# A change to a kernel

A Trainium2 kernel in Tile. Each change is traced through the code before it is run; then its result is given, and at the end why.

## The inputs

From the reference program:

~~~python
D_MODEL = 1024
BATCH = 1
SEQ = 256
DEPTH = 2
N_MIXERS = 2
N_SSM_LAYERS = (DEPTH + 1) // 2
N_ATT_LAYERS = DEPTH // 2
SSM_WIDTH = D_MODEL // 2
SSM_CH = 16
SSM_GROUPS = SSM_WIDTH // SSM_CH
SSM_STATE = 64
DT_MIN, DT_MAX = 1e-3, 1e-1
HEAD_DIM = 64
N_HEADS = D_MODEL // HEAD_DIM
N_KV_HEADS = N_HEADS // 4
KV_GROUP = N_HEADS // N_KV_HEADS
IDX_HEADS = max(4, D_MODEL // 128)
IDX_DIM = 64
TOPK_MAX = 256
Q_BLOCK = 128
ROPE_THETA = 10000.0
ATT_SPLITS = (N_HEADS * HEAD_DIM, N_KV_HEADS * HEAD_DIM, N_KV_HEADS * HEAD_DIM,
              IDX_HEADS * IDX_DIM, IDX_DIM, IDX_HEADS)
ATT_IN_COLS = sum(ATT_SPLITS)
D_FF = 4 * D_MODEL
NORM_EPS = 1e-6
DEPTH_2 = 1
SSD_EXPAND = 2
D_INNER = SSD_EXPAND * D_MODEL
SSD_HEAD_DIM = 64
SSD_HEADS = D_INNER // SSD_HEAD_DIM
SSD_GROUPS = 8
D_STATE = 128
SSD_CONV = 4
SSD_CHUNK = 128
SSD_CONV_DIM = D_INNER + 2 * SSD_GROUPS * D_STATE
SSD_NORM_GROUP = D_INNER // SSD_GROUPS
ATTN_WINDOWS = (128, 512, 2048)
ATTN_BLOCK = 128
def setup_inputs(seed=0):
    out = dict(first_inputs(seed))
    for name, value in second_inputs(seed + 1).items():
        if name != "x":
            out[name + "_2"] = value
    return out
def setup_inputs(seed=0):
    import zlib
    import numpy as np
    out = dict(_drawn_inputs(seed))
    spreads = {}
    factors = {'ssm_lam_re': 49.958,
     'norm1_g_2': 2.832,
     'ssd_conv_b_2': 8.0,
     'd_skip_2': 21.654,
     'ssd_norm_g_2': 4.318,
     'q_norm_g_2': 8.0,
     'k_norm_g_2': 8.0,
     'norm2_g_2': 3.214,
     'ffn_conv_b_2': 8.0}
    for name, (base, spread) in spreads.items():
        noise = np.random.default_rng([zlib.crc32(name.encode()), seed]).standard_normal(out[name].shape)
        drawn = base * np.exp(spread * noise) if base else spread * noise
        out[name] = __import__('jax').numpy.asarray(drawn.astype(out[name].dtype))
    for name, factor in factors.items():
        out[name] = (out[name] * factor).astype(out[name].dtype)
    return out
~~~

## The kernel

This version passes the check below. Parts that the changes do not touch are left out, as marked.

~~~python
import heapq
import math
from contextlib import ExitStack
import numpy as np
import concourse.bass as bass
import concourse.tile as tile
from concourse import mybir
from concourse._compat import with_exitstack
F32 = mybir.dt.float32
F32R = mybir.dt.float32r
I32 = mybir.dt.int32
BF16 = mybir.dt.bfloat16
AF = mybir.ActivationFunctionType
OP = mybir.AluOpType
AX = mybir.AxisListType
PSUM = bass.MemoryType.PSUM
T = 256
DM = 1024
KD = DM // 128
FF = 4096
WU = 1024
MAGIC = 12582912.0
NEG = -1e30
TAKEN = -3e38
EPS = 1e-6
# ... lines 26 to 28 left out
def kernel_body(ctx: ExitStack, tc: tile.TileContext, d: dict, out: bass.AP, stages=None):
# ... lines 30 to 32 left out
    const = ctx.enter_context(tc.tile_pool(name="const", bufs=1))
    act_p = ctx.enter_context(tc.tile_pool(name="acts", bufs=1))
    nrm_p = ctx.enter_context(tc.tile_pool(name="nrm", bufs=2))
    sm_p = ctx.enter_context(tc.tile_pool(name="sm", bufs=4))
    raw_p = ctx.enter_context(tc.tile_pool(name="raw", bufs=4))
    w_p = ctx.enter_context(tc.tile_pool(name="w", bufs=8))
    ps_mm = ctx.enter_context(tc.tile_pool(name="ps_mm", bufs=4, space=PSUM))
    ps_acc = ctx.enter_context(tc.tile_pool(name="ps_acc", bufs=2, space=PSUM))
    ident = const.tile([128, 128], F32, name="ident")
    load(ident, d["c_ident"])
    x = act_p.tile([128, 2, DM], F32, name="x")
    def load_x():
        for h in range(2):
            load(x[:, h, :], d["x"][0, h * 128:(h + 1) * 128, :])
    mhalf = const.tile([128, 8], F32, name="mhalf")
    dve.memset(mhalf, -0.5)
    xTh = act_p.tile([128, 2, KD, 128], F32R, name="xTh")
    xTl = act_p.tile([128, 2, KD, 128], F32R, name="xTl")
    HS = (slice(0, 128), slice(128, 256))
    def mm_tile():
        return ps_mm.tile([128, 512], F32, tag="mm", name="mm")
    def acc_tile():
        return ps_acc.tile([128, 1024], F32, tag="acc", name="acc")
# ... lines 56 to 58 left out
        def __init__(self, due, fn):
            self.due, self.fn, self.done = due, fn, False
        def run(self):
            if not self.done:
                self.done = True
                self.fn()
    def after(delay, fn):
        it = Later(clock[0] + delay, fn)
        clock[1] += 1
        heapq.heappush(pend, (it.due, clock[1], it))
        return it
    def tick(us):
        clock[0] += us
        while pend and pend[0][0] <= clock[0]:
            heapq.heappop(pend)[2].run()
    def need(*items):
        for it in items:
            while it is not None and not it.done:
                due, _, nx = heapq.heappop(pend)
                clock[0] = max(clock[0], due)
                nx.run()
    def split(hi, lo, src):
        act.copy(hi, src)
        dve.tensor_tensor(lo, src, hi.bitcast(F32), OP.subtract)
# ... lines 83 to 85 left out
    def room():
        wide = extra_w["pool"] is not None and stream["units"][stream["sent"]][3] in WIDE
        for p in (extra_w, base_w) if wide else (base_w,):
            if p["n"] < p["cap"]:
                return p
        return None
    def send():
        unit = stream["units"][stream["sent"]]
        src, home = unit[0], room()
# ... lines 95 to 101 left out
        raw = raw_p.tile([128, WU], F32, tag="raw", name="raw")
        hi = wp.tile([128, WU], F32R, tag="wh", name="wh")
        lo = wp.tile([128, WU], F32R, tag="wl", name="wl")
# ... lines 105 to 107 left out
    def pump():
        while stream["sent"] < len(stream["units"]) and room() is not None:
            send()
    def planned(w, r0, nr, c0, ncol):
        per = WU // ncol
        for k in range(0, nr, per):
            m = min(per, nr - k)
            yield k, m, w[(r0 + k) * 128:(r0 + k + m) * 128, c0:c0 + ncol].rearrange("(k p) n -> p k n", p=128)
    def plan(w, r0, nr, c0, ncol):
        stage = stream["stage"]
        stream["plan"].append((id(w), r0, nr, c0, ncol))
        for k, m, src in planned(w, r0, nr, c0, ncol):
            stream["units"].append([src, None, None, stage, None])
# ... lines 121 to 124 left out
        per = WU // ncol
# ... lines 126 to 135 left out
    def consumed(last):
        if last:
            stream["units"][stream["done"]][4]["n"] -= 1
            stream["done"] += 1
            pump()
    def half(t, k, h):
        return t[k][:, HS[h]] if isinstance(t, list) else t[:, h, k, :]
    def tok_mms(dst, aTh, aTl, h, units, k0=0, first=True, last=True, final=None):
        n = units[0][1].shape[1]
        cuts = [(a, min(n, a + 512)) for a in range(0, n, 512)]
        for i, (k, wh, wl, end) in enumerate(units):
            for m, (lhs, rhs) in enumerate(((aTh, wh), (aTh, wl), (aTl, wh))):
                for a, b in cuts:
                    pe.matmul(dst[:, a:b], half(lhs, k0 + k, h), rhs[:, a:b],
                              start=first and i == 0 and m == 0, stop=last and i == len(units) - 1 and m == 2)
            if (h == 1) if final is None else final:
                consumed(end)
            tick(n * 0.00127)
    def feat_mms(dst, aTh, aTl, units, c0, final=False):
        for i, (k, wh, wl, end) in enumerate(units):
            for m, (lhs, rhs) in enumerate(((wh, aTh), (wh, aTl), (wl, aTh))):
                pe.matmul(dst.rearrange("p (h t) -> p h t", h=2), lhs[:, c0:c0 + 128], rhs[:, :, k, :],
                          start=i == 0 and m == 0, stop=i == len(units) - 1 and m == 2)
            if final:
                consumed(end)
            tick(0.327)
    def gain_rows(src):
        g = nrm_p.tile([128, DM], F32, tag="gain", name="gain", bufs=2)
        load(g, src.partition_broadcast(128))
        return g
    HALVES = (slice(0, 512), slice(512, 1024))
    def row_rstd(src):
        ss = sm_p.tile([128, 3], F32, tag="ss", name="ss")
        junk = nrm_p.tile([128, 512], BF16, tag="junk", name="junk", bufs=1)
        for i, cs in enumerate(HALVES):
            act.activation(junk, src[:, cs], AF.Square, accum_out=ss[:, i:i + 1])
        dve.tensor_scalar(ss[:, 2:3], ss[:, 0:1], 1.0 / DM, EPS, OP.mult, OP.add)
        dve.scalar_tensor_tensor(ss[:, 2:3], ss[:, 1:2], 1.0 / DM, ss[:, 2:3], OP.mult, OP.add)
        r = sm_p.tile([128, 1], F32, tag="rstd", name="rstd")
        pool.tensor_tensor(r, ss[:, 2:3], mhalf[:, 0:1], OP.pow)
        return r
    def transposes(src, n=4):
        tp = mm_tile()
        for j in range(n):
            pe.transpose(tp[:, j * 128:(j + 1) * 128], src[:, j * 128:(j + 1) * 128], ident)
        clock[0] += 0.11 * n
        return tp
    def to_T(hi, lo, src, h, nk, plain=None):
        for a in range(0, nk, 4):
            tv = transposes(src[:, a * 128:(a + 4) * 128]).rearrange("p (k t) -> p k t", t=128)
            if plain is not None:
                act.copy(plain[a // 4][:, :, HS[h]], tv)
            else:
                split(hi[:, h, a:a + 4, :], lo[:, h, a:a + 4, :], tv)
    def pre_norm(h, gain, delay, plain=None):
        r = row_rstd(x[:, h, :])
        xs = nrm_p.tile([128, DM], F32, tag="xs", name="xs")
        for cs in HALVES:
            dve.scalar_tensor_tensor(xs[:, cs], x[:, h, cs], r, gain[:, cs], OP.mult, OP.mult)
        xready[h] = after(delay, lambda: to_T(xTh, xTl, xs, h, KD, plain))
    xready = [None, None]
    def post_norm(h, acc, gain):
        r = row_rstd(acc)
        t = nrm_p.tile([128, DM], F32, tag="xs", name="pn_t")
        for cs in HALVES:
            dve.scalar_tensor_tensor(t[:, cs], acc[:, cs], r, gain[:, cs], OP.mult, OP.mult)
            dve.tensor_tensor(x[:, h, cs], x[:, h, cs], t[:, cs], OP.add)
    def add_x(h, acc, scale=None):
        for cs in HALVES:
            if scale is None:
                dve.tensor_tensor(x[:, h, cs], x[:, h, cs], acc[:, cs], OP.add)
            else:
                dve.scalar_tensor_tensor(x[:, h, cs], acc[:, cs], scale, x[:, h, cs], OP.mult, OP.add)
    def relu2(mp, ps):
        r = mp.tile([128, 512], F32, tag="relu", name="relu")
        act.activation(r, ps, AF.Relu)
        dve.tensor_tensor(r, r, ps, OP.mult)
        return r
    EARLY = 2
    NC = FF // 512
    def mlp_plan(i):
        w1, w2 = W["mlp_w1"][i], W["mlp_w2"][i]
        for c in range(EARLY):
            plan(w1, 0, KD, c * 512, 512)
        for c in range(EARLY, NC):
            plan(w1, 0, KD, c * 512, 512)
            plan(w2, (c - EARLY) * 4, 4, 0, DM)
        plan(w2, (NC - EARLY) * 4, 4 * EARLY, 0, DM)
    def mlp(i, fin, hook):
        w1, w2 = W["mlp_w1"][i], W["mlp_w2"][i]
        acc = [acc_tile() for _ in range(2)]
        with tc.tile_pool(name=f"mlp{i}", bufs=2) as mp:
            def hid_tiles():
                return [mp.tile([128, 2, 4, 128], F32R, tag=t, name=t, bufs=3) for t in ("hh", "hl")]
# ... lines 230 to 262 left out
    def s5(hook):
        w_in, w_glu, w_out = d["ssm_w_in"][0], d["ssm_w_glu"][0], d["ssm_w_out"][0]
        NS = 16
        base_w["cap"] = 3
        st = ExitStack()
        pp = st.enter_context(tc.tile_pool(name="s5", bufs=1))
        rp = st.enter_context(tc.tile_pool(name="s5r", bufs=3))
        cosT = [pp.tile([128, 2, T], F32, name=f"cos{i}") for i in range(8)]
        sinT = [pp.tile([128, 2, T], F32, name=f"sin{i}") for i in range(8)]
        BT = pp.tile([128, 2, 4, 128], F32, name="BT")
        CT = pp.tile([128, 2, NS, 32], F32, name="CT")
        u = pp.tile([128, 4, T], F32, name="u")
        par = pp.tile([128, 52], F32, name="par")
        def wslot(tag):
            return w_p.tile([128, WU], F32, tag=tag, name="slot_" + tag)
        prow = sinT[7].rearrange("p e t -> p (e t)")[:16, :384].rearrange("p (j q) -> p j q", j=3)
        ldt = pp.tile([16, 2], F32, name="ldt")
        drow = pp.tile([4, 128], F32, name="drow")
        iota = pp.tile([128, T], F32, name="iota")
# ... lines 282 to 295 left out
        win = []
        for k in range(0, KD, 2):
            t = raw_p.tile([128, WU], F32, tag="raw", name="win")
# ... lines 299 to 301 left out
        halfpi = pp.tile([128, 1], F32, name="halfpi")
# ... lines 303 to 306 left out
        dve.tensor_copy(prow[:, 2, :].rearrange("s (e p) -> s e p", e=2), ldt[:, :, None].to_broadcast([16, 2, 64]))
        tp = mm_tile()
        for j in range(3):
            pe.transpose(tp[:, j * 16:(j + 1) * 16], prow[:, j, :], ident[:16, :16])
        pe.transpose(tp[:, 48:52], drow, ident[:4, :4])
        dve.tensor_copy(par, tp[:, :52])
        lr, li, ld, dsk = par[:, 0:16], par[:, 16:32], par[:, 32:48], par[:, 48:52]
        xTf = [wslot("wh").rearrange("p (k t) -> p k t", t=T), wslot("wl").rearrange("p (k t) -> p k t", t=T)]
        for h in range(2):
            pre_norm(h, g0, 0.0, xTf)
        need(*xready)
        def project(f):
            ps = mm_tile()
            for e in range(2):
                for k in range(KD):
                    pe.matmul(ps[:, e * T:(e + 1) * T], win[k][:, (f + e) * 128:(f + e + 1) * 128],
                              xTf[k // 4][:, k % 4, :], start=k == 0, stop=k == KD - 1)
            act.copy(u[:, f:f + 2], ps.rearrange("p (b t) -> p b t", t=T))
        def turn_C():
            for c in range(2):
                tp = mm_tile()
                for f4 in range(4):
                    pe.transpose(tp[:, f4 * 128:(f4 + 1) * 128], cnat[:, c, f4].rearrange("p e q -> p (e q)"), ident)
                tv = tp.rearrange("p (s e c) -> p s e c", e=2, c=16)
                for e in range(2):
                    es = slice(e * 64, (e + 1) * 64)
                    act.activation(CT[es, c, :, e * 16:(e + 1) * 16], tv[es, :, e, :], AF.Identity, scale=(1.0, -1.0)[c])
        project(0)
        sc = {}
        def s16(nm, dt=F32):
            if nm not in sc:
                sc[nm] = pp.tile([128, NS], dt, name="s_" + nm)
            return sc[nm]
        def exp_small(dst, src, nm):
            k, r, q, ki = s16("ek" + nm), s16("er" + nm), s16("eq" + nm), s16("ei" + nm, I32)
            dve.tensor_scalar(r, src, -86.0, 88.0, OP.max, OP.min)
            dve.tensor_scalar(k, r, 1.0 / math.log(2.0), MAGIC, OP.mult, OP.add)
            dve.tensor_scalar(k, k, -MAGIC, None, OP.add)
            l1 = 0.693359375
            dve.scalar_tensor_tensor(r, k, -l1, r, OP.mult, OP.add)
            dve.scalar_tensor_tensor(r, k, -(math.log(2.0) - l1), r, OP.mult, OP.add)
            dve.tensor_scalar(ki, k, 127.0, 8388608.0, OP.add, OP.mult)
            dve.tensor_scalar(q, r, 1.0 / 5040.0, None, OP.mult)
            for c in (720.0, 120.0, 24.0, 6.0, 2.0, 1.0):
                dve.scalar_tensor_tensor(q, q, 1.0 / c, r, OP.add, OP.mult)
            dve.scalar_tensor_tensor(dst, q, 1.0, ki.bitcast(F32), OP.add, OP.mult)
        mag, dt, th, lrd = s16("mag"), s16("dt"), s16("th"), s16("lrd")
# ... lines 354 to 361 left out
        for c in (c1, c2, c3):
            dve.scalar_tensor_tensor(th, q, -c, th, OP.mult, OP.add)
        f, fh, fln = s16("f"), s16("fh"), s16("fln")
        dve.tensor_scalar(f, th, 1.0 / (2 * math.pi), None, OP.mult)
        M2 = 1.5 * 2.0 ** 11
        dve.tensor_scalar(fh, f, M2, None, OP.add)
        dve.tensor_scalar(fh, fh, -M2, None, OP.add)
        dve.tensor_tensor(fln, fh, f, OP.subtract)
        S2 = 2 * math.pi * (1 - 2.0 ** -22)
        cs1, sn1, fc = s16("cs1"), s16("sn1"), s16("fc")
        dve.tensor_scalar(fc, f, 0.5, -0.5, OP.min, OP.max)
        act.activation(sn1, fc, AF.Sin, scale=S2)
        act.activation(fc, fc, AF.Abs)
        act.activation(cs1, fc, AF.Sin, scale=-S2, bias=halfpi)
        dve.tensor_tensor(lrd, lr, dt, OP.mult)
        exp_small(mag, lrd, "b")
        nr, ni, den, fr, fi, tmp = (s16(n) for n in ("nr", "ni", "den", "fr", "fi", "tmp"))
        dve.tensor_tensor(nr, mag, cs1, OP.mult)
        dve.tensor_scalar(nr, nr, -1.0, None, OP.add)
        dve.tensor_tensor(ni, mag, sn1, OP.mult)
        dve.tensor_tensor(den, lr, lr, OP.mult)
        dve.tensor_tensor(tmp, li, li, OP.mult)
# ... lines 384 to 395 left out
        for c in range(2):
            dve.tensor_tensor(b1, bnat[:, c], frb, OP.mult)
            dve.tensor_tensor(b2, bnat[:, 1 - c], fib, OP.mult)
            for e in range(2):
                es = slice(e * 64, (e + 1) * 64)
                dve.tensor_tensor(bpad[es, c, :, e, :], b1[es], b2[es], OP.subtract if c == 0 else OP.add)
        for c in range(2):
            tp = mm_tile()
            for f4 in range(4):
                pe.transpose(tp[:, f4 * 128:(f4 + 1) * 128],
                             bpad[:, c, f4 * 4:(f4 + 1) * 4].rearrange("p s e c -> p (s e c)"), ident)
            act.copy(BT[:, c], tp.rearrange("p (f q) -> p f q", q=128))
        def cols(i):
            a, s4 = divmod(i, 4)
            return [(2 * a + e) * 4 + s4 for e in range(2)]
        bus = {}
        def drive(i):
            a, s4 = divmod(i, 4)
            bu = bus[i] = acc_tile().rearrange("p (c f t) -> p c f t", c=2, f=2)
            qs = slice(s4 * 32, s4 * 32 + 32)
            for c in range(2):
                for e in range(2):
                    pe.matmul(bu[:, c, e, :], BT[qs, c, 2 * a + e, :], u[qs, 2 * a + e, :],
                              start=True, stop=True, tile_position=(s4 * 32, 0))
        drive(0)
        project(2)
        drive(1)
        turn_C()
        big = pp.tile([128, 1], F32, name="big")
        dve.memset(big, MAGIC)
        def table(i):
            A, K = cosT[i], sinT[i]
            L = rp.tile([128, 2, T], F32, tag="tab", name="tab", bufs=2)
            for e, sn in enumerate(cols(i)):
                act.activation(A[:, e], iota, AF.Identity, scale=fh[:, sn:sn + 1])
                act.activation(K[:, e], iota, AF.Identity, scale=f[:, sn:sn + 1], bias=big)
                act.activation(L[:, e], iota, AF.Identity, scale=fln[:, sn:sn + 1])
            dve.scalar_tensor_tensor(K, K, -MAGIC, A, OP.add, OP.subtract)
            dve.tensor_tensor(K, K, L, OP.add)
            dve.tensor_scalar(K, K, 0.5, -0.5, OP.min, OP.max)
            act.activation(A, K, AF.Abs)
            act.activation(sinT[i], K, AF.Sin, scale=-S2)
            act.activation(cosT[i], A, AF.Sin, scale=-S2, bias=halfpi)
        AHEAD = 3
        for i in range(AHEAD):
            table(i)
        def slots(w, n, ncol):
            o = []
            m = WU // ncol
            for k in range(0, n, m):
                t = wslot(("wh", "wl")[(k // m) % 2])
                load(t.rearrange("p (k n) -> p k n", n=ncol),
                     w[k * 128:(k + m) * 128, :].rearrange("(k p) n -> p k n", p=128))
                o += [t[:, j * ncol:(j + 1) * ncol] for j in range(m)]
            return o
        wg = slots(w_glu, 4, 512)
        wo = slots(w_out, 4, DM)
        hook()
        yps, prods = {}, {}
        def turn_in(i):
            bu, cs, sn = bus.pop(i), cosT[i], sinT[i]
            t1, t2, z1, z2, p3, p4 = prods[i] = [
                rp.tile([128, 2, T], F32, tag=f"r{n}", name=f"r{n}", bufs=2 if n in (2, 3) else 3) for n in range(6)]
            dve.tensor_tensor(t1, bu[:, 0], cs, OP.mult)
            dve.tensor_tensor(t2, bu[:, 1], sn, OP.mult)
            pool.tensor_tensor(t1, t1, t2, OP.add)
            dve.tensor_tensor(p3, bu[:, 1], cs, OP.mult)
            dve.tensor_tensor(p4, bu[:, 0], sn, OP.mult)
            pool.tensor_tensor(p3, p3, p4, OP.subtract)
        def turn_out(i):
            cs, sn = cosT[i], sinT[i]
            t1, t2, z1, z2, p3, p4 = prods[i]
            for z, t in ((z1, t1), (z2, p3)):
                for e, cn in enumerate(cols(i)):
                    dve.tensor_tensor_scan(z[:, e], mag[:, cn:cn + 1].to_broadcast([128, T]), t[:, e], 0.0,
                                           OP.mult, OP.add)
            dve.tensor_tensor(t1, z1, cs, OP.mult)
            dve.scalar_tensor_tensor(t2, z2, -1.0, sn, OP.mult, OP.mult)
            dve.tensor_tensor(p3, z1, sn, OP.mult)
            dve.tensor_tensor(p4, z2, cs, OP.mult)
            prods[i] = ((0, t1), (0, t2), (1, p3), (1, p4))
        def emit_y(i):
            a, s4 = divmod(i, 4)
            if s4 == 0:
                yps[a] = [mm_tile() for _ in range(2)]
            qs = slice(s4 * 32, s4 * 32 + 32)
            for e, cn in enumerate(cols(i)):
                for n, (c, pr) in enumerate(prods[i]):
                    pe.matmul(yps[a][e][qs, :T], CT[:, c, cn, :], pr[:, e, :], start=n == 0, stop=n == 3,
                              tile_position=(0, s4 * 32))
            if s4 == 3:
                for e in range(2):
                    f4 = 2 * a + e
                    dve.scalar_tensor_tensor(u[:, f4], u[:, f4], dsk[:, f4:f4 + 1], yps[a][e][:, :T], OP.mult, OP.add)
        def gelu(a):
            for e in range(2):
                act.activation(u[:, 2 * a + e], u[:, 2 * a + e], AF.Gelu_apprx_tanh)
        gps = []
        def glu(f4, k0):
            for k in (k0, k0 + 1):
                pe.matmul(gps[f4][:, :T], wg[k][:, f4 * 128:(f4 + 1) * 128], u[:, k, :], start=k == 0, stop=k == 3)
        turn_in(0)
        for i in range(8):
            if i + 2 < 8:
                drive(i + 2)
            if i + 1 < 8:
                turn_in(i + 1)
            if i + AHEAD < 8:
                table(i + AHEAD)
            turn_out(i)
            emit_y(i)
            if i in (5, 7):
                gelu(i == 7)
            if i == 6:
                for g in (acc_tile(), acc_tile()):
                    gps += [g[:, cs] for cs in HALVES]
            if i >= 6:
                for f4 in (2 * i - 12, 2 * i - 11):
                    glu(f4, 0)
        base_w["cap"] = 5
        pump()
        uh = [cosT[k // 2][:, k % 2] for k in range(4)]
        v = [sinT[k // 2][:, k % 2] for k in range(4)]
        for a in range(2):
            act.activation(cosT[a], u[:, 2 * a:2 * a + 2], AF.Copy, scale=0.5)
        for f4 in range(4):
            glu(f4, 2)
            act.activation(v[f4], gps[f4][:, :T], AF.Tanh, scale=0.5)
            dve.scalar_tensor_tensor(v[f4], v[f4], 1.0, uh[f4], OP.add, OP.mult)
        for h in range(2):
            acc = acc_tile()
            for k in range(4):
                for cs in HALVES:
                    pe.matmul(acc[:, cs], v[k][:, HS[h]], wo[k][:, cs], start=k == 0, stop=k == 3)
            tick(6.9)
            fin(h, acc)
        base_w["cap"] = 8
        st.close()
    def rope(dst, tmp, src, cos, sin, nh):
        cb = cos[:, None, :].to_broadcast([128, nh, 64])
        dve.tensor_tensor(dst, src, cb, OP.mult)
        for a, b in ((0, 32), (32, 0)):
            sb = sin[:, None, a:a + 32].to_broadcast([128, nh, 32])
            dve.tensor_tensor(tmp[:, :, a:a + 32], src[:, :, b:b + 32], sb, OP.mult)
        dve.tensor_tensor(dst, dst, tmp, OP.add)
    def heads(t):
        return t.rearrange("p (n e) -> p n e", e=64)
    def dsa_plan():
        w_in, w_out = W["att_w_in"][0], W["att_w_out"][0]
        for n in range(2):
            plan(w_in, 0, KD, 1536 + 292 * n, 292)
        for c0 in (1024, 0, 512):
            plan(w_in, 0, KD, c0, 512)
        plan(w_out, 0, KD, 0, DM)
    def dsa(hook):
        w_in, w_out = W["att_w_in"][0], W["att_w_out"][0]
        st = ExitStack()
        sp = st.enter_context(tc.tile_pool(name="dsa", bufs=1))
        rp = st.enter_context(tc.tile_pool(name="dsat", bufs=2))
        cosr = sp.tile([128, 2, 64], F32, name="cosr")
        sinr = sp.tile([128, 2, 64], F32, name="sinr")
        base = sp.tile([128, T], F32, name="base")
# ... lines 558 to 560 left out
        pj = sp.tile([128, 2, 584], F32, name="pj")
        wis = sp.tile([128, 2, 8], F32, name="wis")
        qiT = sp.tile([128, 2, 4, 128], F32, name="qiT")
        kiT = sp.tile([128, T], F32, name="kiT")
        bias = sp.tile([128, 2, T], F32, name="bias")
        kv = sp.tile([128, 2, 512], F32, name="kv")
        kT = sp.tile([128, 4, T], F32, name="kT")
        qT = sp.tile([128, 2, 8, 128], F32, name="qT")
        NK = (128, 256)
        ti, tk, tq, tix = {}, {}, {}, {}
        def idx_T(h, io):
# ... lines 572 to 576 left out
            sco = rp.tile([128, T], F32, tag="sco", name="sco")[:, :nk]
            def scores(j0):
# ... lines 579 to 587 left out
                for e in range(2):
                    rel = rp.tile([128, per, nk], F32, tag="PT", name="rel")
# ... lines 590 to 599 left out
            def topk(j0):
                scores(j0)
                bs = base[:, T - nk:]
                dve.scalar_tensor_tensor(sco, bs, 1e30, sco, OP.add, OP.add)
                m8 = rp.tile([128, 8], F32, tag="m8", name="m8")
                for _ in range(8):
                    dve.max(m8, sco)
                    dve.match_replace(sco, m8, sco, TAKEN)
                dve.tensor_scalar(sco, sco, TAKEN, 1e30, OP.is_equal, OP.mult)
                dve.tensor_tensor(bias[:, h, :nk], sco, bs, OP.add)
# ... lines 610 to 612 left out
                def first():
                    scores(0)
                    tix[h] = after(2.0, lambda: topk(2))
                tix[h] = after(1.5, first)
        units = [block(w_in, 0, KD, 1536 + 292 * n, 292) for n in range(2)]
        for h in range(2):
# ... lines 619 to 624 left out
            io = rp.tile([128, 10, 64], F32, tag="S", name="io")
            it = rp.tile([128, 9, 64], F32, tag="rt", name="it", bufs=1)
# ... lines 627 to 629 left out
        def tok_chunk(c0, fn):
            units = block(w_in, 0, KD, c0, 512)
            for h in range(2):
                ps = mm_tile()
                tok_mms(ps, xTh, xTl, h, units)
                fn(h, ps)
        def on_kv(h, ps):
            act.copy(kv[:, h], ps)
            kr = rp.tile([128, 4, 2, 64], F32, tag="S", name="kr")
            kt = rp.tile([128, 4, 64], F32, tag="rt", name="kt", bufs=1)
            rope(kr[:, :, 0, :], kt, heads(kv[:, h, :256]), cosr[:, h], sinr[:, h], 4)
            act.copy(kr[:, :, 1, :], kr[:, :, 0, :])
            tk[h] = after(3.0, lambda: act.copy(
                kT[:, :, HS[h]], transposes(kr.rearrange("p n a e -> p (n a e)")).rearrange("p (j t) -> p j t", t=128)))
        def on_q(n):
            def fn(h, ps):
                qr = rp.tile([128, 8, 64], F32, tag="S", name="qr")
                qt = rp.tile([128, 8, 64], F32, tag="rt", name="qt", bufs=1)
                rope(qr, qt, heads(ps), cosr[:, h], sinr[:, h], 8)
                tq[h, n] = after(3.6, lambda: act.copy(
                    qT[:, h, n * 4:n * 4 + 4],
                    transposes(qr.rearrange("p n e -> p (n e)")).rearrange("p (j t) -> p j t", t=128)))
            return fn
        oh, ol = xTh, xTl
        fins = {}
        def att(h, n):
# ... lines 656 to 661 left out
            S = rp.tile([128, 4, T], F32, tag="S", name="S")[:, :, :nk]
            mx = rp.tile([128, 4], F32, tag="mx", name="mx")
            den = rp.tile([128, 4], F32, tag="den", name="den")
# ... lines 665 to 681 left out
            def turn_P():
                PTs = []
                for s in range(nk // 128):
# ... lines 685 to 688 left out
                    PT = rp.tile([128, 2, 2, 128], F32, tag="PT", name="PT")
                    act.copy(PT, tp.rearrange("p (j e t) -> p j e t", j=2, e=2))
                    PTs.append(PT)
                def pv():
                    ops = mm_tile()
                    for s, PT in enumerate(PTs):
                        for e in range(2):
                            pe.matmul(ops[e * 64:e * 64 + 64, :256].rearrange("p (j t) -> p j t", j=2),
                                      kv[:, s, 256 + n * 64:256 + n * 64 + 64], PT[:, :, e, :],
                                      start=s == 0, stop=s == nk // 128 - 1, tile_position=(0, e * 64))
                    clock[0] += 0.5 * len(PTs)
                    split(oh[:, h, 2 * n:2 * n + 2, :], ol[:, h, 2 * n:2 * n + 2, :],
                          ops[:, :256].rearrange("p (j t) -> p j t", j=2))
                fins[h, n] = after(1.1, pv)
            fins[h, n] = after(3.2 + nk * 0.011, turn_P)
        def settle(h):
            for n in range(4):
                need(starts[h, n])
                while not fins[h, n].done:
                    need(fins[h, n])
# ... lines 709 to 722 left out
    ZC, XC, DTC, QC, KC, VC, GSC, GAC = 0, 2048, 6144, 6176, 7712, 9248, 10784, 11808
# ... lines 724 to 739 left out
        for k0 in range(0, 16, 4):
            plan(wsp, k0, 4, 0, DM)
        plan(wo, 0, KD, 0, DM)
    def mix2(hook):
        w_in, wsp, wap, wo = (W[n][0] for n in ("w_in_2", "w_ssd_proj_2", "w_attn_proj_2", "w_out_2"))
        st = ExitStack()
        lp = st.enter_context(tc.tile_pool(name="m2l", bufs=1))
        dtcs = lp.tile([128, 2, 64], F32, name="dtcs")
        csT = lp.tile([32, 2, T], F32R, name="csT")
        dec = lp.tile([128, 32], F32, name="dec")
        cwb = lp.tile([128, 5, 32], F32, name="cwb")
        sng = lp.tile([128, 16], F32, name="sng")
        dsk = lp.tile([128, 16], F32, name="dsk")
        epsc = lp.tile([128, 1], F32, name="epsc")
        dve.memset(epsc, EPS)
        ga = lp.tile([128, 2, DM], F32, name="ga")
        xp = st.enter_context(tc.tile_pool(name="m2x", bufs=34))
        xbc = [xp.tile([128, T], F32, tag="f1k", name="xbc") for _ in range(32)]
        yst = ExitStack()
        yp = yst.enter_context(tc.tile_pool(name="m2y", bufs=1))
        yah = yp.tile([128, 2, 4, 128], F32R, name="yah")
        yal = yp.tile([128, 2, 4, 128], F32R, name="yal")
        def tok_chunk(c0, fn):
            units = block(w_in, 0, KD, c0, 512)
            for h in range(2):
                ps = mm_tile()
                tok_mms(ps, xTh, xTl, h, units)
                fn(h, ps)
        def feat_chunk(c0, fn):
            units = block(w_in, 0, KD, c0, 512)
            for b in range(0, 4, 2):
                ps = mm_tile().rearrange("p (b t) -> p b t", t=T)
                for e in range(2):
                    feat_mms(ps[:, e, :], xTh, xTl, units, (b + e) * 128, b + e == 3)
                fn(b, ps)
        def dt_part():
            dtb = lp.tile([32, 2], F32, name="dtb")
# ... lines 777 to 782 left out
            dk = lp.tile([16, 2], F32, name="dk")
# ... lines 784 to 796 left out
            negA = lp.tile([32, 1], F32, name="negA")
# ... lines 798 to 817 left out
            one = lp.tile([32, 1], F32, name="one")
# ... lines 819 to 825 left out
            def turn_dt():
                tp = mm_tile()
                for c in range(2):
                    pe.transpose(tp[:, c * 64:(c + 1) * 64], dt2[:, HS[c]], ident[:64, :64])
                pe.transpose(tp[:, 128:160], last, ident[:32, :32])
                dve.tensor_copy(dtcs, tp[:, :128].rearrange("p (c k) -> p c k", c=2))
                dve.tensor_copy(dec, tp[:, 128:160])
            return after(12.0, turn_dt)
        def conv_chunk(c):
            def fn(b, ps):
                for e in range(2):
                    ft = c * 4 + b + e
                    o = xbc[ft]
                    act.activation(o, ps[:, e, :], AF.Identity, scale=cwb[:, 3, ft:ft + 1], bias=cwb[:, 4, ft:ft + 1])
                    for s in (1, 2, 3):
                        dve.scalar_tensor_tensor(o[:, s:], ps[:, e, :T - s], cwb[:, 3 - s, ft:ft + 1], o[:, s:],
                                                 OP.mult, OP.add)
                    th = cv_p.tile([128, T], F32, tag="th", name="th", bufs=1)
                    act.activation(th, o, AF.Tanh)
                    dve.scalar_tensor_tensor(o, th, 1.0, o, OP.add, OP.mult)
            feat_chunk(XC + c * 512, fn)
        ast = ExitStack()
        ap = ast.enter_context(tc.tile_pool(name="m2a", bufs=1))
        at_p = ast.enter_context(tc.tile_pool(name="m2at", bufs=2))
        cv_p = at_p
        mask = ap.tile([128, 3, 2, 128], F32, name="mask2")
        small(mask, d["c_mask2"])
        gq = ap.tile([128, 2], F32, name="gq")
# ... lines 854 to 857 left out
        def attention(rd):
            qT, kT, v, fins = live[rd]
            psum = {}
            def item(h, hp, e):
# ... lines 862 to 869 left out
                P = at_p.tile([128, 768], F32, tag="P2", name="P2")[:, :nb * 128]
                mx = at_p.tile([128, 2], F32, tag="mx2", name="mx2")
# ... lines 872 to 878 left out
                def turn_P():
                    PTs = []
                    for b0 in range(0, nb, 3):
                        tp = transposes(P[:, b0 * 128:(b0 + 3) * 128], 3)
                        PT = at_p.tile([128, 384], F32, tag="PT2", name="PT2")
# ... lines 884 to 903 left out
        def settle(fins):
            for k in list(fins):
                while not fins[k].done:
                    need(fins[k])
        for rd in range(2):
            qT = ap.tile([128, 6, T], F32, tag="qT2", name="qT2")
            kT = ap.tile([128, 6, T], F32, tag="kT2", name="kT2")
            v = ap.tile([128, 2, 3, 256], F32, tag="v2", name="v2")
            turned = []
            def proj(c0, gs, rd=rd):
                units = {g: block(w_in, 0, KD, c0 + g * 512 + rd * 256, 256) for g in gs}
                pss = {g: mm_tile().rearrange("p (h n) -> p h n", h=2) for g in gs}
                for h in range(2):
                    need(xready[h])
                    for g in gs:
                        tok_mms(pss[g][:, h], xTh, xTl, h, units[g])
                return pss
            def qk(w, g, ps, qT=qT, kT=kT):
                pv = ps.rearrange("p h (n e) -> p (h n) e", e=64)
                dst = (qT, kT)[w]
                qs = at_p.tile([128, 8, 64], F32, tag="P2", name="qs")
                ss = at_p.tile([128, 8], F32, tag="qss", name="qss")
                act.activation(qs, pv, AF.Square)
                dve.tensor_reduce(ss, qs, AX.X, OP.add)
                rr = at_p.tile([128, 8], F32, tag="qrr", name="qrr")
# ... lines 929 to 931 left out
                def turn():
                    tp = transposes(qs.rearrange("p n e -> p (n e)"))
                    act.activation(dst[:, g * 2:g * 2 + 2].rearrange("p j (h t) -> p h j t", h=2),
                                   tp.rearrange("p (h j t) -> p h j t", h=2, j=2), AF.Identity, scale=gq[:, w:w + 1])
# ... lines 936 to 956 left out
        def gate(dst, c0, n):
            tok_chunk(c0 + n * 512, lambda h, ps: act.activation(dst[:, h, HALVES[n]], ps, AF.Tanh, scale=0.5))
# ... lines 959 to 970 left out
        gp = st.enter_context(tc.tile_pool(name="m2g", bufs=1))
        gs = gp.tile([128, 2, DM], F32, name="gs")
        yh, yl = {}, {}
        sst = ExitStack()
        sp = sst.enter_context(tc.tile_pool(name="m2s", bufs=1))
        stp = sst.enter_context(tc.tile_pool(name="m2st", bufs=1))
        sel = sp.tile([32, 32], F32R, name="sel")
        act.copy(sel, ident[:32, :32])
        triT = sp.tile([128, 128], F32, name="triT")
        small(triT, d["c_triT"])
        ones = sp.tile([128, 128], F32, name="ones")
        dve.memset(ones, 1.0)
        zs, ys, nps_t, gl = {}, {}, {}, {}
        def group(g):
            BT, CT = xbc[16 + g], xbc[24 + g]
            R = acc_tile().rearrange("p (h c l) -> p h c l", h=4, c=2)
# ... lines 987 to 991 left out
            X = stp.tile([128, 2, 4, 64], F32, tag="X", name="X")
# ... lines 993 to 1004 left out
            Xd = stp.tile([128, 4, 64], F32, tag="Xd", name="Xd")
            dve.tensor_tensor(Xd, X[:, 0], dec[:, 4 * g:4 * g + 4, None].to_broadcast([128, 4, 64]), OP.mult)
            Bt = stp.tile([128, 128], F32, tag="Bt", name="Bt")
            act.copy(Bt, cb[:, 256:384])
            CB = stp.tile([128, 2, 128], F32, tag="CB", name="CB")
            dve.tensor_tensor(CB, cb[:, :256].rearrange("p (c l) -> p c l", c=2),
                              triT[:, None, :].to_broadcast([128, 2, 128]), OP.mult)
            prev = stp.tile([128, 4, 64], F32, tag="prev", name="prev")
            Ms = []
            for c in range(2):
                M = stp.tile([128, 4, 128], F32, tag=f"M{c}", name=f"M{c}")
# ... lines 1016 to 1020 left out
            E = stp.tile([128, 4, 128], F32, tag="sq", name="E")
# ... lines 1022 to 1025 left out
            def state():
                pps = mm_tile()
                pe.matmul(pps[:, :256], Bt, Xd.rearrange("p h q -> p (h q)"), start=True, stop=True)
                clock[0] += 0.45
                act.copy(prev, heads(pps[:, :256]))
                gl[g] = after(5.5, outputs)
            def outputs():
# ... lines 1033 to 1044 left out
                y = ys[g] = stp.tile([128, 2, T], F32, tag=f"y{g % 2}", name="y")
# ... lines 1046 to 1051 left out
                sq = stp.tile([128, 2, T], F32, tag="sq", name="sq")
                act.activation(sq, y, AF.Square)
                gl[g] = after(3.2, lambda: norm(sq))
            def norm(sq):
# ... lines 1056 to 1063 left out
                rs = stp.tile([128, 2, T], F32, tag="sq", name="rsd")
                act.activation(rs, nps.rearrange("p (g t) -> p g t", g=2), AF.Sqrt, scale=1.0 / 1024, bias=epsc)
                dve.reciprocal(rs, rs)
                for gg in (g - 1, g):
                    y = ys[gg]
                    dve.tensor_tensor(y, y, rs[:, gg % 2:gg % 2 + 1, :].to_broadcast([128, 2, T]), OP.mult)
                    for f2 in range(2):
                        ft = 2 * gg + f2
                        yh[ft] = xp.tile([128, T], F32R, tag="f1k", name="yh")
                        yl[ft] = xp.tile([128, T], F32R, tag="f1k", name="yl")
# ... lines 1074 to 1077 left out
        def need_z(g):
            assert g // 2 in zs
        def z_chunk(c):
            z = stp.tile([128, 4, T], F32, tag="z2", name="z2", bufs=2)
            def on_z(b, ps):
                act.activation(z[:, b:b + 2], ps, AF.Tanh, scale=0.5)
                dve.scalar_tensor_tensor(z[:, b:b + 2], z[:, b:b + 2], 1.0, ps, OP.add, OP.mult)
            feat_chunk(ZC + c * 512, on_z)
            zs[c] = z
        def wait_group(g):
            while not gl[g].done:
                need(gl[g])
# ... lines 1090 to 1111 left out
        for k0 in range(0, 16, 4):
# ... lines 1113 to 1127 left out
    NI = NFT2 // 2
    def ffn2_plan():
        wu, wd = W["w_up_2"][0], W["w_down_2"][0]
        for i in range(NI):
            for hf in range(2):
                plan(wu, 0, KD, hf * FF2 + i * 256, 256)
            if i >= EARLY:
                plan(wd, 2 * (i - EARLY), 2, 0, DM)
        plan(wd, 2 * (NI - EARLY), 2 * EARLY, 0, DM)
    def ffn2(hook):
        wu, wd = W["w_up_2"][0], W["w_down_2"][0]
        st = ExitStack()
        fp = st.enter_context(tc.tile_pool(name="ffn2", bufs=1))
        ft_p = st.enter_context(tc.tile_pool(name="ffn2t", bufs=2))
        prm = fp.tile([88, 2, 128], F32, name="prm2")
# ... lines 1143 to 1146 left out
        cwb = fp.tile([128, 4, 44], F32, name="cwb2")
        acc = [acc_tile() for _ in range(2)]
        def conv(hf, i, src):
            a = ft_p.tile([128, 2, T], F32, tag=f"cv{hf}", name=f"cv{hf}")
            for e in range(2):
                c = hf * NFT2 + 2 * i + e
                act.activation(a[:, e, :], src[:, e, :], AF.Identity, scale=cwb[:, 2, c:c + 1], bias=cwb[:, 3, c:c + 1])
                for s in (1, 2):
                    dve.scalar_tensor_tensor(a[:, e, s:], src[:, e, :T - s], cwb[:, 2 - s, c:c + 1], a[:, e, s:],
                                             OP.mult, OP.add)
            return a
        def gated(av):
            act.activation(av[0], av[0], AF.Silu)
            dve.tensor_tensor(av[0], av[0], av[1], OP.mult)
            hh = ft_p.tile([128, 2, 2, 128], F32R, tag="hh2", name="hh2", bufs=3)
            hl = ft_p.tile([128, 2, 2, 128], F32R, tag="hl2", name="hl2", bufs=3)
            split(hh, hl, av[0].rearrange("p b (h t) -> p h b t", h=2))
            return hh, hl
        early = [[block(wu, 0, KD, hf * FF2 + i * 256, 256) for hf in range(2)] for i in range(EARLY)]
        pre = [fp.tile([128, 4, T], F32, name=f"pre{i}") for i in range(EARLY)]
# ... lines 1167 to 1171 left out
        for h in range(2):
            need(xready[h])
            for i in range(EARLY):
# ... lines 1175 to 1177 left out
                tk = ft_p.tile([128, 512], F32, tag="tk", name="tk")
                act.copy(tk, ps)
                def turn(h=h, i=i, tk=tk):
                    act.copy(pre[i][:, :, HS[h]], transposes(tk).rearrange("p (b t) -> p b t", t=128))
                    if h == 1:
                        hid[i] = gated([conv(hf, i, pre[i][:, 2 * hf:2 * hf + 2]) for hf in range(2)])
                hdl[i, h] = after(1.4, turn)
        def down(p):
            units = block(wd, 2 * p, 2, 0, DM)
            for h in range(2):
                tok_mms(acc[h], *hid[p], h, units, 0, p == 0, False)
# ... lines 1189 to 1207 left out
    WIDE = ("mlp0", "dsa", "mlp1", "ffn2")
    order = ["s5", "mlp0", "dsa", "mlp1", "mix2", "ffn2"]
    todo = [s for s in order if stages is None or s in stages]
    W = {n: [d[n][j] for j in range(d[n].shape[0])] for n in (
# ... lines 1212 to 1225 left out
    def fin(h, acc):
        name, nxt = now["name"], now["next"]
        if name in post_g:
            post_norm(h, acc, now["post"])
        else:
            add_x(h, acc, 0.5 if name == "mix2" else None)
        if nxt:
            pre_norm(h, now["pre"], 9.5 if name in post_g else 6.0)
        else:
            nc.sync.dma_start(out[0, HS[h], :], x[:, h, :])
    def hook():
        if now["name"] in post_g:
            now["post"] = gain_rows(post_g[now["name"]])
        if now["next"]:
            now["pre"] = gain_rows(pre_g[now["next"]])
# ... lines 1241 to 1246 left out
    for i, name in enumerate(todo):
        now.update(name=name, next=todo[i + 1] if i + 1 < len(todo) else None)
        if name in WIDE:
            if wx is None:
                wx = ExitStack()
                extra_w["pool"] = wx.enter_context(tc.tile_pool(name="wx" + name, bufs=extra_w["cap"]))
# ... lines 1253 to 1258 left out
def _constants():
    t = np.arange(128)
    c = {"c_ident": np.eye(128), "c_iota": np.tile(np.arange(T), (128, 1))}
# ... lines 1262 to 1277 left out
_INS = ["x", "norm_g", "mlp_w1", "mlp_w2", "ssm_w_in", "ssm_lam_re", "ssm_lam_im", "ssm_log_dt", "ssm_b_re", "ssm_b_im",
# ... lines 1279 to 1282 left out
def kernel(**inputs):
# ... lines 1284 to 1290 left out
    for name, a in data.items():
        arrays[f"in_{name}_dram"] = a
        aps[name] = nc.dram_tensor(f"in_{name}_dram", a.shape, mybir.dt.from_np(a.dtype), kind="ExternalInput").ap()
    out = nc.dram_tensor("out_0_dram", (1, T, DM), F32, kind="ExternalOutput").ap()
# ... lines 1295 to 1299 left out
~~~

## The check

Each version is built for the chip and then run in the instruction-level simulator with its race detector on. The run must end, and the outputs must be finite and agree with the reference within bounds. A version can fail by a data race, a semaphore race, a deadlock, NaN or inf, wrong values, a read of memory that it has not written, or a refusal by the build. The simulator fills memory that was never written with NaN and refuses most reads of bytes that still belong to an earlier tile. Tile gives a tile its slot at its first write; tiles of one tag take their slots in the order in which the code first writes them, while other ready work may be reordered; a deadlock over slots is found when the kernel is built.

## Change 1, to the kernel above

~~~diff
--- before.py
+++ after.py
@@ -164,11 +164,12 @@
         load(g, src.partition_broadcast(128))
         return g
     HALVES = (slice(0, 512), slice(512, 1024))
+    squared = [None]
     def row_rstd(src):
         ss = sm_p.tile([128, 3], F32, tag="ss", name="ss")
         junk = nrm_p.tile([128, 512], BF16, tag="junk", name="junk", bufs=1)
         for i, cs in enumerate(HALVES):
-            act.activation(junk, src[:, cs], AF.Square, accum_out=ss[:, i:i + 1])
+            squared[0] = act.activation(junk, src[:, cs], AF.Square, accum_out=ss[:, i:i + 1])
         dve.tensor_scalar(ss[:, 2:3], ss[:, 0:1], 1.0 / DM, EPS, OP.mult, OP.add)
         dve.scalar_tensor_tensor(ss[:, 2:3], ss[:, 1:2], 1.0 / DM, ss[:, 2:3], OP.mult, OP.add)
         r = sm_p.tile([128, 1], F32, tag="rstd", name="rstd")
@@ -317,11 +318,10 @@
         need(*xready)
         def project(f):
             ps = mm_tile()
-            for e in range(2):
-                for k in range(KD):
-                    pe.matmul(ps[:, e * T:(e + 1) * T], win[k][:, (f + e) * 128:(f + e + 1) * 128],
-                              xTf[k // 4][:, k % 4, :], start=k == 0, stop=k == KD - 1)
-            act.copy(u[:, f:f + 2], ps.rearrange("p (b t) -> p b t", t=T))
+            for k in range(KD):
+                pe.matmul(ps[:, :T], win[k][:, f * 128:(f + 1) * 128], xTf[k // 4][:, k % 4, :],
+                          start=k == 0, stop=k == KD - 1)
+            act.copy(u[:, f], ps[:, :T])
         def turn_C():
             for c in range(2):
                 tp = mm_tile()
@@ -370,9 +370,10 @@
         S2 = 2 * math.pi * (1 - 2.0 ** -22)
         cs1, sn1, fc = s16("cs1"), s16("sn1"), s16("fc")
         dve.tensor_scalar(fc, f, 0.5, -0.5, OP.min, OP.max)
-        act.activation(sn1, fc, AF.Sin, scale=S2)
-        act.activation(fc, fc, AF.Abs)
-        act.activation(cs1, fc, AF.Sin, scale=-S2, bias=halfpi)
+        with tc.issue_after(squared[0].ins):
+            act.activation(sn1, fc, AF.Sin, scale=S2)
+            act.activation(fc, fc, AF.Abs)
+            act.activation(cs1, fc, AF.Sin, scale=-S2, bias=halfpi)
         dve.tensor_tensor(lrd, lr, dt, OP.mult)
         exp_small(mag, lrd, "b")
         nr, ni, den, fr, fi, tmp = (s16(n) for n in ("nr", "ni", "den", "fr", "fi", "tmp"))
@@ -405,40 +406,49 @@
                 pe.transpose(tp[:, f4 * 128:(f4 + 1) * 128],
                              bpad[:, c, f4 * 4:(f4 + 1) * 4].rearrange("p s e c -> p (s e c)"), ident)
             act.copy(BT[:, c], tp.rearrange("p (f q) -> p f q", q=128))
-        def cols(i):
-            a, s4 = divmod(i, 4)
-            return [(2 * a + e) * 4 + s4 for e in range(2)]
+        def rows(i, e):
+            s4 = i % 2 * 2 + e
+            return s4, slice(s4 * 32, s4 * 32 + 32)
         bus = {}
         def drive(i):
-            a, s4 = divmod(i, 4)
-            bu = bus[i] = acc_tile().rearrange("p (c f t) -> p c f t", c=2, f=2)
-            qs = slice(s4 * 32, s4 * 32 + 32)
+            bu = bus[i] = acc_tile().rearrange("p (e c t) -> p c e t", c=2, e=2)
             for c in range(2):
                 for e in range(2):
-                    pe.matmul(bu[:, c, e, :], BT[qs, c, 2 * a + e, :], u[qs, 2 * a + e, :],
+                    s4, qs = rows(i, e)
+                    pe.matmul(bu[:, c, e, :], BT[qs, c, i // 2, :], u[qs, i // 2, :],
                               start=True, stop=True, tile_position=(s4 * 32, 0))
         drive(0)
+        drive(1)
+        project(1)
+        turn_C()
         project(2)
-        drive(1)
-        turn_C()
+        project(3)
         big = pp.tile([128, 1], F32, name="big")
         dve.memset(big, MAGIC)
-        def table(i):
+        def table(i, lean):
             A, K = cosT[i], sinT[i]
-            L = rp.tile([128, 2, T], F32, tag="tab", name="tab", bufs=2)
-            for e, sn in enumerate(cols(i)):
+            for e in range(2):
+                sn = 2 * i + e
                 act.activation(A[:, e], iota, AF.Identity, scale=fh[:, sn:sn + 1])
-                act.activation(K[:, e], iota, AF.Identity, scale=f[:, sn:sn + 1], bias=big)
-                act.activation(L[:, e], iota, AF.Identity, scale=fln[:, sn:sn + 1])
+                if lean:
+                    act.activation(K[:, e], iota, AF.Identity, scale=f[:, sn:sn + 1], bias=big)
+                else:
+                    dve.tensor_scalar(K[:, e], iota, f[:, sn:sn + 1], MAGIC, OP.mult, OP.add)
             dve.scalar_tensor_tensor(K, K, -MAGIC, A, OP.add, OP.subtract)
-            dve.tensor_tensor(K, K, L, OP.add)
+            if lean:
+                for e in range(2):
+                    act.activation(A[:, e], iota, AF.Identity, scale=fln[:, 2 * i + e:2 * i + e + 1])
+                dve.tensor_tensor(K, K, A, OP.add)
+            else:
+                for e in range(2):
+                    dve.scalar_tensor_tensor(K[:, e], iota, fln[:, 2 * i + e:2 * i + e + 1], K[:, e], OP.mult, OP.add)
             dve.tensor_scalar(K, K, 0.5, -0.5, OP.min, OP.max)
             act.activation(A, K, AF.Abs)
             act.activation(sinT[i], K, AF.Sin, scale=-S2)
             act.activation(cosT[i], A, AF.Sin, scale=-S2, bias=halfpi)
-        AHEAD = 3
+        AHEAD = 6
         for i in range(AHEAD):
-            table(i)
+            table(i, False)
         def slots(w, n, ncol):
             o = []
             m = WU // ncol
@@ -466,33 +476,33 @@
             cs, sn = cosT[i], sinT[i]
             t1, t2, z1, z2, p3, p4 = prods[i]
             for z, t in ((z1, t1), (z2, p3)):
-                for e, cn in enumerate(cols(i)):
-                    dve.tensor_tensor_scan(z[:, e], mag[:, cn:cn + 1].to_broadcast([128, T]), t[:, e], 0.0,
-                                           OP.mult, OP.add)
+                for e in range(2):
+                    dve.tensor_tensor_scan(z[:, e], mag[:, 2 * i + e:2 * i + e + 1].to_broadcast([128, T]), t[:, e],
+                                           0.0, OP.mult, OP.add)
             dve.tensor_tensor(t1, z1, cs, OP.mult)
             dve.scalar_tensor_tensor(t2, z2, -1.0, sn, OP.mult, OP.mult)
             dve.tensor_tensor(p3, z1, sn, OP.mult)
             dve.tensor_tensor(p4, z2, cs, OP.mult)
             prods[i] = ((0, t1), (0, t2), (1, p3), (1, p4))
         def emit_y(i):
-            a, s4 = divmod(i, 4)
-            if s4 == 0:
-                yps[a] = [mm_tile() for _ in range(2)]
-            qs = slice(s4 * 32, s4 * 32 + 32)
-            for e, cn in enumerate(cols(i)):
+            f4 = i // 2
+            if i % 2 == 0:
+                yps[f4] = mm_tile()
+            for e in range(2):
+                s4, qs = rows(i, e)
                 for n, (c, pr) in enumerate(prods[i]):
-                    pe.matmul(yps[a][e][qs, :T], CT[:, c, cn, :], pr[:, e, :], start=n == 0, stop=n == 3,
+                    pe.matmul(yps[f4][qs, :T], CT[:, c, 2 * i + e, :], pr[:, e, :], start=n == 0, stop=n == 3,
                               tile_position=(0, s4 * 32))
-            if s4 == 3:
-                for e in range(2):
-                    f4 = 2 * a + e
-                    dve.scalar_tensor_tensor(u[:, f4], u[:, f4], dsk[:, f4:f4 + 1], yps[a][e][:, :T], OP.mult, OP.add)
-        def gelu(a):
-            for e in range(2):
-                act.activation(u[:, 2 * a + e], u[:, 2 * a + e], AF.Gelu_apprx_tanh)
+            if i % 2 == 1:
+                dve.scalar_tensor_tensor(u[:, f4], u[:, f4], dsk[:, f4:f4 + 1], yps[f4][:, :T], OP.mult, OP.add)
+        def gelu(f4):
+            act.activation(u[:, f4], u[:, f4], AF.Gelu_apprx_tanh)
+            act.activation(uh[f4], u[:, f4], AF.Copy, scale=0.5)
         gps = []
-        def glu(f4, k0):
-            for k in (k0, k0 + 1):
+        uh = [cosT[k // 2][:, k % 2] for k in range(4)]
+        v = [sinT[k // 2][:, k % 2] for k in range(4)]
+        def glu(k):
+            for f4 in range(4):
                 pe.matmul(gps[f4][:, :T], wg[k][:, f4 * 128:(f4 + 1) * 128], u[:, k, :], start=k == 0, stop=k == 3)
         turn_in(0)
         for i in range(8):
@@ -501,25 +511,21 @@
             if i + 1 < 8:
                 turn_in(i + 1)
             if i + AHEAD < 8:
-                table(i + AHEAD)
+                table(i + AHEAD, True)
             turn_out(i)
-            emit_y(i)
-            if i in (5, 7):
-                gelu(i == 7)
-            if i == 6:
+            if i == 7:
                 for g in (acc_tile(), acc_tile()):
                     gps += [g[:, cs] for cs in HALVES]
-            if i >= 6:
-                for f4 in (2 * i - 12, 2 * i - 11):
-                    glu(f4, 0)
+                for k in range(3):
+                    glu(k)
+            emit_y(i)
+            if i >= 3 and i % 2 == 1:
+                for f4 in ((0, 1) if i == 3 else (i // 2,)):
+                    gelu(f4)
         base_w["cap"] = 5
         pump()
-        uh = [cosT[k // 2][:, k % 2] for k in range(4)]
-        v = [sinT[k // 2][:, k % 2] for k in range(4)]
-        for a in range(2):
-            act.activation(cosT[a], u[:, 2 * a:2 * a + 2], AF.Copy, scale=0.5)
+        glu(3)
         for f4 in range(4):
-            glu(f4, 2)
             act.activation(v[f4], gps[f4][:, :T], AF.Tanh, scale=0.5)
             dve.scalar_tensor_tensor(v[f4], v[f4], 1.0, uh[f4], OP.add, OP.mult)
         for h in range(2):
~~~

### Trace

1. The hunks, in order.
- `row_rstd`: keeps the last Square activation in `squared[0]`.
- `project(f)`: one feature block per call, `ps[:, :T]`, writes `u[:, f]`.
- Three activations on `sn1`, `fc`, `cs1` go under `tc.issue_after(squared[0].ins)`.
- `cols` becomes `rows(i, e)`; `drive` gets layout `(e c t)`, reads block `i // 2`; call order is drive(0), drive(1), project(1), turn_C, project(2), project(3).
- `table(i, lean)`: column `2*i+e`, tag `tab` removed, `AHEAD = 6`.
- `turn_out`: `mag` column `2*i+e`.
- `emit_y`: one `mm` tile per `f4`; `gelu(f4)` also writes `uh[f4]`; `glu(k)` loops over `f4`.
- Main loop and tail: new order of `glu`, `emit_y`, `gelu`; `glu(3)` after `pump()`.

2. `issue_after`. The last `row_rstd` before this point is `pre_norm(1, g0, 0.0, xTf)`, so `squared[0]` is its second Square on ScalarE. Could the edge form a cycle? That Square reads only `x[:, 1]` and writes `junk` and `ss`; nothing in its inputs derives from `fc`, and it stands earlier in the trace. No cycle arises. `.ins` on the returned value cannot be checked: lines 30 to 32, which define `act`, are left out.

3. `project`. `project(0)` now writes only `u[:, 0]`. drive(0) and drive(1) read block `0 // 2 = 1 // 2 = 0`, written already. drive(2), drive(3) need block 1, drive(4), drive(5) block 2, drive(6), drive(7) block 3; all come in the loop, after project(1..3). Each group starts at `k == 0` in a fresh bank of 256 fp32 columns. `xTf` and `win` are now read until project(3); where `pump` takes one of their slots later, Tile makes that write follow the release.

4. Index mapping. The old state column was `(2a+e)*4 + s4`, that is `f4*4 + s4`. New: `f4 = i // 2`, `s4 = i % 2 * 2 + e`, so the column is `4*(i//2) + 2*(i%2) + e = 2i + e`. i=0: columns 0, 1, rows 0:32, 32:64. i=3: f4=1, s4=2, 3, columns 6, 7 = 4+2, 4+3. i=7: f4=3, columns 14, 15. `fh`, `f`, `fln`, `mag` and `CT` all use `2*i+e`, which agrees with `BT[qs, c, i // 2]`.

5. `drive` and PSUM banks. The two `e` values now use different row tiles in one `acc` tile. The Trainium skill, "PSUM — Partial Sum Buffer", warns that different row tiles must not write the same bank at once. Does that happen? With `p (e c t)`, the offset is `e*512 + c*256`: e=0 covers columns 0:512 (first bank), e=1 covers 512:1024 (second bank). For i=0: row tile 0 writes (c0,e0) at 0:256 and (c1,e0) at 256:512; row tile 32 writes 512:768 and 768:1024. Each bank has one row tile, so the rearrange closes it. The second `start=True` in a bank clears bits, not data, and each group is a single matmul. On slot reuse drive(i+2) has the same `s4` per bank as drive(i) and follows the reads of `turn_in(i)`. `bu[:, 0]` is now `[128, 2, T]` with step 512 over two banks, a read the same page family measures as landing in the next bank; it is the only PSUM input of each `tensor_tensor`.

6. `acc` slots (2). drive(0), drive(1) fill both; `turn_in(0)` frees the first; trip i runs drive(i+2) into the slot freed by `turn_in(i)`. drive(7) is at i=5, `turn_in(6)` at i=5, `turn_in(7)` at i=6. The `gps` tiles are first written at i=7, after both releases. The output `acc` tiles need the `gps` release, which depends on `glu(3)` and the Tanh loop, neither waiting on `acc`.

7. `table`. Non-lean: A = iota·fh; K = iota·f + MAGIC on VectorE with a pointer scalar and an immediate; then K = (K − MAGIC) − A; then K += iota·fln. This equals the old sum. VectorE may round the product before the add, where ScalarE fuses; can the integer differ? Only near a half, where the residue is about ±0.5 either way, clamped by `0.5, -0.5`, with sine near 0 and cosine near −1 on both sides. Lean: A is read by the subtract, rewritten with iota·fln, added, then rewritten by Abs; Tile orders these on the one tile. Removing `L` drops only its slot waits.

8. `sinT[7]` also holds `prow`. table(7) now runs at i=1 (1+6), table(6) at i=0. `prow` is last read by the transposes into `tp` before `par` is copied, and table(7) depends on `fh`, derived from `par`. Lines 282 to 295, 303 to 306 and 384 to 395, which define `bnat`, `cnat`, `bpad`, `b1`, `b2`, are left out; their printed uses, `turn_C()` and the `BT` transposes included, all precede the first `table` call in both versions, so any sharing with `cosT` or `sinT` keeps its trace order.

9. `emit_y`. i=0 writes partitions 0:32 and 32:64 of `yps[0]`, i=1 writes 64:96 and 96:128; all four quadrants of `[:, :T]` are written before the read at odd i. Each quadrant's group starts at `n == 0` and clears only its own quadrant. These are column tiles, which may share a bank. At i=7 the `glu` matmuls between emit_y(6) and emit_y(7) go to `gps` banks. One `mm` tile is held across two trips, fewer than the two held across four before. `u[:, f4]` is overwritten at i=2f4+1, after drive(2f4+1), traced two trips earlier or before the loop.

10. `uh` inside `gelu`. `uh[0], uh[1]` live in `cosT[0]`, `uh[2], uh[3]` in `cosT[1]`. Is a cosine table overwritten while needed? `cosT[0]` is last read in turn_out(0), `cosT[1]` in turn_out(1). `uh[0], uh[1]` are written at i=3, `uh[2]` at i=5, `uh[3]` at i=7, all later. No later `table` touches tiles 0 or 1. `uh` is bound before the first `gelu` call. gelu runs once per block: 0 and 1 at i=3 (finished at i=1 and i=3, `emit_y(3)` precedes), 2 at i=5, 3 at i=7. The Copy follows the Gelu, as the old Copy did.

11. `glu`. At i=7, k=0, 1, 2 read blocks already through Gelu (i=3, 3, 5). `glu(3)` follows gelu(3). The four groups interleave, but `gps[0..3]` are the `HALVES` of two tiles, four separate banks, each started at `k == 0` and stopped at `k == 3`. `v` in `sinT[0]`, `sinT[1]` is written last. The Trainium skill, "ScalarE: Activation LUTs", says table loads are placed before each activation needing one; the extra switches cost time only.

12. Space shrinks: `tab` (2 × 2048 bytes per partition) is gone and nothing is added.

13. Weighing. No fault follows from the printed lines. The riskiest new access is two row tiles writing one `acc` tile in `drive`, closed by `rearrange("p (e c t) -> p c e t", c=2, e=2)`, which gives each row tile its own bank. The residual risks are `.ins` and unprinted aliases. The version is expected to pass.

Verdict before the run: it passes the check (chance of passing: 85 in 100).

### Result

The version passed the check.

## Why change 1 passed

A near version failed with a data race:

~~~text
PsumBankConflict: PSUM bank conflict (core 0): PE WRITE(acc_312) and the earlier PE WRITE(acc_312) both use PSUM bank 4, partitions 0-31, and nothing orders them: the earlier instruction is PE instruction #33 and engine PE is only synchronized with PE instructions through #32. PSUM collision: two Tensor Engine matmuls from different row tiles (stationary operands at SBUF partitions 0 and 32, tiling mode 32x128) write the same PSUM bank quadrant (partitions 0-127 and 0-127) without ordering. The PE array runs different row tiles of one tiling mode concurrently; on trn2 this is NRT error 1004 (PSUM_COLLISION) at 4 or more fp32 columns per matmul and silently wrong sums at 1-2 columns.
[cut]
~~~

From that version to this one:

~~~diff
--- before.py
+++ after.py
@@ -412,5 +412,5 @@
         bus = {}
         def drive(i):
-            bu = bus[i] = acc_tile().rearrange("p (c f t) -> p c f t", c=2, f=2)
+            bu = bus[i] = acc_tile().rearrange("p (e c t) -> p c e t", c=2, e=2)
             for c in range(2):
                 for e in range(2):
~~~

The change made the two matmuls of one `c` in `drive` come from different row tiles: `rows(i, e)` gives `s4 = i % 2 * 2 + e`, so drive(0) uses stationary partitions 0 and 32. In the earlier kernel `s4` was fixed within a `drive`, so one row tile wrote both banks and the layout `p (c f t)` was safe.

The near version kept that layout. The offset is `c*512 + e*256`, so for `c = 0` row tile 0 wrote columns 0:256 and row tile 32 wrote 256:512, both in one 512-column bank. The message reports this: two PE writes to `acc_312` in bank 4, from "stationary operands at SBUF partitions 0 and 32", PE instruction #33 unordered with the later one. These are likely the `c = 0` matmuls of drive(0).

The rule, stated alike by the message and by the Trainium skill, "PSUM — Partial Sum Buffer": different row tiles of one tiling mode must not write one PSUM bank quadrant at the same time, and software must order them.

`rearrange("p (e c t) -> p c e t", c=2, e=2)` makes the offset `e*512 + c*256`. Columns 0:512 belong to `e = 0` and 512:1024 to `e = 1`, so each bank has one row tile. This version was not run on a chip.

The trace in hindsight. Step 5 decided it: one bank per row tile through the rearrange. Step 5's "On slot reuse drive(i+2) has the same `s4` per bank as drive(i)" assumes that the two slots alternate; that was a guess, and the wait for the reads of `turn_in` is what orders the reuse. Step 7's "sine near 0 and cosine near −1" holds on recount, at a clamped residue of ±0.5. Steps 2 and 8 rested on left-out lines: `.ins` on the value that `act.activation` returns, and possible aliases of `cosT` and `sinT`. The pass settles both for the build and the simulator. Step 3's "bank of 256 fp32 columns" is wrong in its number: a bank holds 512, and `project` writes the first 256. Step 11's "extra switches" do not appear in the printed order: the last `table` call is now at i=1, before the first `gelu` at i=3, and Copy is in every table set. Neither slip bears on the verdict.

To carry over. When a change makes the row of `tile_position` vary among the matmuls that write one PSUM tile, compute each output's column offset from the rearrange and check that, in each 512-column fp32 bank, no partition quadrant is written by two row tiles of one tiling mode unless a TensorE wait or an explicit drain orders the two writes.
